# A change to a kernel

A Trainium2 kernel in raw Bass for eight cores. Each change is traced through the code before it is run; then its result is given, and at the end why.

## The inputs

From the reference program:

~~~python
D_MODEL = 2048
BATCH = 4
SEQ = 2048
DEPTH = 1
DEC_BATCH = 128
DEC_SEQ = 8
D_MIX = 2 * D_MODEL
GATE_WIDTH = D_MIX // 2
GATE_HEADS = 16
GATE_HEAD_DIM = GATE_WIDTH // GATE_HEADS
CHUNK = 128
SSM_WIDTH = D_MIX - GATE_WIDTH
SSM_HEAD_DIM = 64
SSM_HEADS = SSM_WIDTH // SSM_HEAD_DIM
SSM_GROUPS = 4
SSM_STATE = 128
SSM_CONV = 4
SSM_CHUNK = 128
SSM_CONV_DIM = SSM_WIDTH + 2 * SSM_GROUPS * SSM_STATE
IN_DIM = 2 * GATE_WIDTH + SSM_WIDTH + SSM_CONV_DIM + SSM_HEADS
D_FF = 11 * D_MODEL // 4
FFN_CONV = 3
EPS = 1e-6
def setup_inputs(seed: int = 0) -> dict:
    key = jax.random.key(seed)
    ks = jax.random.split(key, 32)
    nrm = jax.random.normal
    f32 = jnp.float32
    dt0 = jnp.exp(jax.random.uniform(ks[12], (DEPTH, SSM_HEADS), f32, np.log(1e-3), np.log(1e-1)))
    return {
        "x_prompt": nrm(ks[0], (BATCH, SEQ, D_MODEL), f32),
        "x_sample": nrm(ks[1], (DEC_BATCH, DEC_SEQ, D_MODEL), f32),
        "state_ssm": 0.1 * nrm(ks[2], (DEPTH, DEC_BATCH, SSM_HEADS, SSM_HEAD_DIM, SSM_STATE), f32),
        "state_ssm_conv": nrm(ks[3], (DEPTH, DEC_BATCH, SSM_CONV - 1, SSM_CONV_DIM), f32),
        "state_ffn_conv": nrm(ks[4], (DEPTH, DEC_BATCH, FFN_CONV - 1, 2 * D_FF), f32),
        "norm_mix_pre": 1.0 + 0.1 * nrm(ks[5], (DEPTH, D_MODEL), f32),
        "w_in": nrm(ks[6], (DEPTH, D_MODEL, IN_DIM), f32) * D_MODEL ** -0.5,
        "gate_ln_g": 1.0 + 0.1 * nrm(ks[7], (DEPTH, GATE_WIDTH), f32),
        "gate_ln_b": 0.01 * nrm(ks[8], (DEPTH, GATE_WIDTH), f32),
        "gate_w_s": nrm(ks[9], (DEPTH, GATE_HEADS, CHUNK, CHUNK), f32) * CHUNK ** -0.5,
        "gate_b_s": 1.0 + 0.1 * nrm(ks[10], (DEPTH, GATE_HEADS, CHUNK), f32),
        "ssm_conv_w": nrm(ks[11], (DEPTH, SSM_CONV, SSM_CONV_DIM), f32) * SSM_CONV ** -0.5,
        "ssm_conv_b": 0.01 * nrm(ks[13], (DEPTH, SSM_CONV_DIM), f32),
        "ssm_dt_bias": dt0 + jnp.log(-jnp.expm1(-dt0)),
        "ssm_a_log": jnp.log(jax.random.uniform(ks[14], (DEPTH, SSM_HEADS), f32, 1.0, 16.0)),
        "ssm_d": 1.0 + 0.1 * nrm(ks[15], (DEPTH, SSM_HEADS), f32),
        "ssm_norm_w": 1.0 + 0.1 * nrm(ks[16], (DEPTH, SSM_WIDTH), f32),
        "w_out": nrm(ks[17], (DEPTH, D_MIX, D_MODEL), f32) * D_MIX ** -0.5,
        "norm_mix_post": 1.0 + 0.1 * nrm(ks[18], (DEPTH, D_MODEL), f32),
        "norm_ffn_pre": 1.0 + 0.1 * nrm(ks[19], (DEPTH, D_MODEL), f32),
        "ffn_w_up": nrm(ks[20], (DEPTH, D_MODEL, 2 * D_FF), f32) * D_MODEL ** -0.5,
        "ffn_conv_w": nrm(ks[21], (DEPTH, FFN_CONV, 2 * D_FF), f32) * FFN_CONV ** -0.5,
        "ffn_conv_b": 0.01 * nrm(ks[22], (DEPTH, 2 * D_FF), f32),
        "ffn_w_down": nrm(ks[23], (DEPTH, D_FF, D_MODEL), f32) * D_FF ** -0.5,
        "norm_ffn_post": 1.0 + 0.1 * nrm(ks[24], (DEPTH, D_MODEL), f32),
    }
~~~

## The kernel

This version passes the check below. Parts that the changes do not touch are left out, as marked.

~~~python
import contextlib
import numpy as np
import concourse.bass as bass
import concourse.mybir as mybir
from concourse.bass_utils import run_bass_kernel_spmd
F32 = mybir.dt.float32
BF16 = mybir.dt.bfloat16
AF = mybir.ActivationFunctionType
ALU = mybir.AluOpType
D = 2048
DFF = 5632
EPS = 1e-6
NEG = -30000.0
NSLOT = 4
ADD, SUB, MUL, MAX, POW = ALU.add, ALU.subtract, ALU.mult, ALU.max, ALU.pow
# ... lines 16 to 24 left out
WCOL = {"A": [(0, 512)], "B": [(0, 321), (321, 321)]}
# ... lines 26 to 28 left out
DCH = {"A": [(0, 510)], "B": [(0, 321), (321, 321)]}
PIECES = {"L1": [(0, 256), (256, 256)], "L2": [(512, 256), (768, 256)], "A": [(5, 256), (261, 256)],
# ... lines 31 to 33 left out
def mk(base, free):
    d0 = list(base.ap)[0]
    return bass.AP(base.tensor, base.offset, [[d0[0], d0[1]]] + [[s, c] for (s, c) in free])
class Sig:
# ... lines 38 to 42 left out
    def ev(self, *key):
        self.n += 1
        self.at[key] = self.n
        return 1
    def dma(self, *key):
        self.n += 16
        self.at[key] = self.n
        return 16
    def of(self, *key):
        return self.at[key] if self.strict else self.at.get(key, 1)
# ... lines 53 to 70 left out
def emit(nc, tables, strict):
# ... lines 72 to 75 left out
    def outp(name, shape):
        return nc.dram_tensor(name, list(shape), F32, kind="ExternalOutput").ap()
# ... lines 78 to 81 left out
    sstT = inp("sstT", [16, 128, 2048])
# ... lines 83 to 92 left out
    wsT_d = {"p": inp("wsTp", [128, 2048]), "s": inp("wsTs", [128, 2048])}
# ... lines 94 to 103 left out
    cvx_d = nc.dram_tensor("cvx", [2, 128, 2048], F32, kind="Internal").ap()
# ... lines 105 to 116 left out
    onesb = sb("onesb", [128, 128], BF16)
# ... lines 118 to 120 left out
    selj = sb("selj", [128, 16])
    c2048 = sb("c2048", [128, 128])
    c512 = sb("c512", [128, 128])
# ... lines 124 to 127 left out
    ps = es.enter_context(nc.psum_tensor("psum", [128, 8, 512], F32))
# ... lines 129 to 137 left out
    nmp, nfp, lng, lnb, snw, dpair, nmo, nfo = (vec[:, i, :] for i in range(8))
    dtb, alog = (h32[:, i, :] for i in range(2))
    def place(at, name, shape, dt=F32):
        with contextlib.ExitStack() as st:
            if at > 0:
                alloc(st, "pad", [128, int(at * 512)], BF16)
            return alloc(st, name, shape, dt)
# ... lines 145 to 188 left out
    mix = {"A": place(24.5, "mix", [128, 32, 514], BF16), "B": place(40.5, "mix", [128, 32, 642], BF16)}
    MO = {"A": 0, "B": 2}
    xs = {"A": place(57, "xs", [128, 16, 514], BF16), "B": place(89, "xs", [128, 16, 640], BF16)}
    BT = {"A": place(73.25, "BT", [128, 4, 514], BF16), "B": place(109, "BT", [128, 4, 640], BF16)}
    CT = {"A": place(77.5, "CT", [128, 4, 514], BF16), "B": place(114, "CT", [128, 4, 640], BF16)}
# ... lines 194 to 199 left out
    gv = {"A": place(89, "gv", [128, 5, 2048], BF16), "B": place(141.5, "gv", [128, 5, 2048], BF16)}
# ... lines 201 to 214 left out
    gst = place(119.5, "gst", [128, 5, 8])
    selp = {"A": place(156, "selp", [128, 16, 128], BF16), "B": place(50.5, "selp", [128, 16, 128], BF16)}
    xdtdS = place(8, "xdtdS", [128, 2048], BF16)
    BtS = place(19.5, "BtS", [128, 512], BF16)
    Ej = place(162.75, "Ej", [128, 16, 32])
    daj = place(147, "daj", [128, 16, 32])
    GT = {"A": fit([(148, 160), (57, 81.5)], ("wst", [128, 2048], F32), ("Q", [128, 16, 128], F32),
                   ("wsTp", [128, 16, 128], BF16), ("gu0", [128, 640], F32), ("gu1", [128, 640], F32),
                   ("t2", [128, 640], F32)),
          "B": fit([(0, 8), (89, 114), (81.5, 89), (20.5, 24.5), (32.5, 40.5), (14, 18.5)], ("Q", [128, 16, 128], F32),
                   ("EpS", [128, 4, 512], F32), ("wsTp", [128, 16, 128], BF16), ("wsTs", [128, 16, 128], BF16),
                   ("sj0", [128, 1024], F32), ("sj1", [128, 1024], F32), ("Btm", [128, 512], BF16),
# ... lines 227 to 232 stand in the diff
    mo = {"A": place(57, "mo", [128, 16, 512]), "B": place(89, "mo", [128, 16, 642])}
    CH = {"A": {"sq": [place(19.5, "sqw", [128, 512]), place(21.5, "sqw", [128, 512])], "acc": place(12, "accw", [128, 512]),
                "rs": place(24.5, "rsw", [128, 512]), "xr": [place(28.5 + 2 * i, "xr", [128, 512]) for i in range(4)]},
          "B": {"sq": [place(129.5, "sqw", [128, 642]), place(132.0625, "sqw", [128, 642])],
                "acc": place(134.625, "accw", [128, 642]), "rs": place(137.1875, "rsw", [128, 642]),
# ... lines 238 to 244 left out
    FI = {"A": {"sq": [place(141 + 2 * i, "sqf", [128, 510]) for i in range(2)], "acc": place(145, "accf", [128, 510]),
                "rs": place(147, "rsf", [128, 510]), "x1": [place(133 + 2 * i, "x1r", [128, 510]) for i in range(4)]},
          "B": {"sq": [place(137 + 2.5625 * i, "sqf", [128, 642]) for i in range(2)], "acc": place(142.25, "accf", [128, 642]),
# ... lines 248 to 262 left out
    st_in = [sig("st_in%d" % i) for i in range(4)]
    st_out = [sig("st_out%d" % i) for i in range(4)]
    misc_out = sig("misc_out")
    cvx_out = sig("cvx_out")
    cv_out = [sig("cv_out%d" % i) for i in range(2)]
    mm = sig("gemm_done")
    sx = sig("small_mm_done")
    ae = sig("act_evac")
    aq = sig("act_step")
    de = sig("dve_evac")
    dq = sig("dve_step")
    po = sig("pool_step")
    wfree = tables.setdefault("wfree", {})
# ... lines 276 to 289 left out
    wcur = [0]
    def pe_w(pe):
        j = wcur[0]
        pe.wait_ge(wload[j % NSLOT].h, wload[j % NSLOT].of(j))
        wcur[0] += 1
        return wslot[j % NSLOT]
# ... lines 296 to 302 left out
    def pb(*key):
        return ps[:, bank_of[key], :]
    def pe_bank(pe, nb, *freed):
        b = ring["n"] % nb
        ring["n"] += 1
        if b in ring["free"]:
            s, key = ring["free"][b]
            pe.wait_ge(s.h, s.of(*key))
        ring["free"][b] = (freed[0], freed[1:])
        bank_of[freed[1:]] = b
        return ps[:, b, :]
# ... lines 314 to 387 left out
        for c0, n in runs:
# ... lines 389 to 393 left out
    def pe_lite_T(pe, g, u):
# ... lines 395 to 401 left out
        dst = bf(ps[:, 6, 0:256])
# ... lines 403 to 423 left out
    def pe_lite(pe, g):
        pe_dt(pe, g)
        for u in range(20):
            if u % 2 == 0:
                W = pe_w(pe)
# ... lines 429 to 443 left out
    def pe_xmain(pe, g):
# ... lines 445 to 447 left out
        for u in range(24):
            if u % 2 == 0:
                W = pe_w(pe)
# ... lines 451 to 459 left out
    def pe_z(pe, g):
        for c in range(16):
            if c % 2 == 0:
                W = pe_w(pe)
            for ck, (c0, n, o0) in enumerate(ZCH[g]):
                bk = pe_bank(pe, 4, de, "z", g, c, ck)
# ... lines 466 to 503 left out
    def pe_vunit(pe, g, b, i, Wa, Wb):
        if g == "A":
            h, c0 = (h7, 0) if i == 4 else (hA, 5 + 128 * i)
        else:
            h, c0 = hB, 3 + 128 * i
        bk = pe_bank(pe, 1, de, "vraw", g, b, i)
        for k in range(16):
            W = Wa if k < 8 else Wb
            o = pe.matmul(bk, h[:, k, c0:c0 + 128], W[:, (k % 8) * 512:(k % 8 + 1) * 512], start=(k == 0), stop=(k == 15))
        o.then_inc(mm.h, mm.ev("v", g, b, i))
    def pe_ssd(pe, g):
# ... lines 515 to 536 left out
        def front(s):
            i, q = s // 4, s % 4
            t0, kd = tcol(g, i), skind(g, i)
# ... lines 540 to 546 left out
            for k in (2 * q, 2 * q + 1):
# ... lines 548 to 553 left out
                bk = ps[:, 3 + k % 2, :]
# ... lines 555 to 602 left out
        def mean(s):
# ... lines 604 to 611 left out
        for s in range(nstep + 2):
# ... lines 613 to 627 left out
            if s >= 2:
                mean(s - 2)
# ... lines 630 to 632 left out
    def pe_gate(pe, g):
        t = GT[g]
        pe.wait_ge(de.h, de.of("D", g, 4 * SSDT[g] - 1))
        pe.wait_ge(de.h, de.of("Stadd", g, 15))
        pe.wait_ge(aq.h, aq.of("ln", "rst", g, 15))
        if g == "B":
            for q in range(4):
                if q >= 2:
                    pe.wait_ge(ae.h, ae.of("EpS", q - 2))
                for b in range(4):
                    h = 8 * q + 2 * b
                    o = pe.matmul(ps[:, 6 + q % 2, b * 128:(b + 1) * 128], selp[g][:, h // 2, :], csT[:, 4, :])
                o.then_inc(sx.h, sx.ev("RpS", q))
        def rows():
# ... lines 647 to 656 stand in the diff
                pe.wait_ge(de.h, de.of("Q", g, 15))
                pe.wait_ge(dq.h, dq.of("nrmv", g))
                pe.wait_ge(aq.h, aq.of("nrm", g, 4))
            else:
                pe.wait_ge(de.h, de.of("t2", g, h - 1))
            for i in range(4):
                pe.matmul(ps[:, 4, i * 128:(i + 1) * 128], gv[g][:, i, h * 128:(h + 1) * 128], t["wsTp"][:, h, :])
            if g == "A":
                o = pe.matmul(ps[:, 5, 0:2], gv[g][:, 4, h * 128:(h + 1) * 128], t["wsTp"][:, h, 126:128])
            else:
                o = pe.matmul(ps[:, 5, 0:128], gv[g][:, 4, h * 128:(h + 1) * 128], t["wsTs"][:, h, :])
            o.then_inc(sx.h, sx.ev("gs", g, h))
        for h in range(16):
            if h % 2 == 0:
                W = pe_w(pe)
            for ck, (c0, n, o0) in enumerate(ZCH[g]):
                bk = pe_bank(pe, 4 if g == "A" else 3, ae, "gu", g, h, ck)
                for k in range(16):
                    kk = (h % 2) * 16 + k
# ... lines 676 to 683 stand in the diff
                rows()
# ... lines 685 to 703 stand in the diff
        yo = ps[:, 3, 0:64]
        pe.wait_ge(aq.h, aq.of("sjb", n))
        if n == 0:
            pe.wait_ge(ae.h, ae.of("EpS", 3))
        if n >= 1:
            pe.wait_ge(de.h, de.of("yoj", n - 1))
        for b in range(8):
            bb = 8 * hf + b
            o = pe.matmul(yo[:, b * 8:(b + 1) * 8], t["sjb%d" % (n % 2)][:, b * 128:(b + 1) * 128],
                          CT["B"][:, bb // 4, 512 + 8 * j:520 + 8 * j])
        o.then_inc(sx.h, sx.ev("yoj", n))
        if hf == 0:
            pe.wait_ge(dq.h, dq.of("Btm", j))
        for r in range(2):
            q = 2 * hf + r
            if n:
                pe.wait_ge(de.h, de.of("sn", n - 1, r))
            pe.matmul(ps[:, 6 + r, :], t["Btm"][:, q * 128:(q + 1) * 128], xdtdS[:, q * 512:(q + 1) * 512]
# ... lines 722 to 741 stand in the diff
    def pe_chain_mean(pe, g, which):
        if (which, g) == ("x", "A"):
            pe.wait_ge(po.h, po.of("accx", 15))
        else:
            pe.wait_ge(dq.h, dq.of("acc", which, g))
        acc = FI[g]["acc"] if which == "f" else CH[g]["acc"]
        cols = DCH[g] if which == "f" else WCOL[g]
        for ck, (c0, n) in enumerate(cols):
            if which == "x":
                pe.wait_ge(aq.h, aq.of("rs", "m", g))
            o = pe.matmul(ps[:, CB + ck, 0:n], c2048[:, :], acc[:, c0:c0 + n])
        o.then_inc(sx.h, sx.ev("mean", which, g))
    CB = 6
    def pe_up(pe, g):
        h = h2[g]
        for c in range(44):
            W = pe_w(pe)
            for z in range(2):
                for ck, (c0, n, o0, npr, s) in enumerate(UCH[g]):
                    bk = pe_bank(pe, 6, de, "fconv", g, c, z, ck)
# ... lines 762 to 777 left out
    def pe_down(pe, g):
        for f in range(16):
            bk = [pe_bank(pe, 6, ae, "fo", g, f, ck) for ck in range(len(DCH[g]))]
            for half in range(2):
                W = pe_w(pe)
# ... lines 783 to 837 left out
        before = None if first else (("L1", 0) if (g, p) == ("L2", 0) else norm_before(g, p))
# ... lines 839 to 855 left out
        for c0, n, src in parts:
# ... lines 857 to 859 left out
        a.activation(out, out, AF.Exp, scale=-0.5).then_inc(aq.h, aq.ev(*key))
# ... lines 861 to 867 left out
    def act_chain_rs(a, g, which):
        a.wait_ge(sx.h, sx.of("mean", which, g))
        dst = CH[g]["acc"] if (which, g) == ("x", "A") else (FI[g]["rs"] if which == "f" else CH[g]["rs"])
# ... lines 871 to 884 left out
        a.activation(e1, e1, AF.Exp, scale=-1.0).then_inc(aq.h, aq.ev())
        a.wait_ge(aq.h, aq.n)
        a.activation(e1, e1, AF.Ln, bias=1.0).then_inc(aq.h, aq.ev("sp", g))
# ... lines 888 to 913 left out
    def act_silu(a, g, u):
# ... lines 915 to 933 left out
        else:
            dst = BT[g] if c < 20 else CT[g]
# ... lines 936 to 1005 left out
    def act_ssd(a, g):
# ... lines 1007 to 1021 left out
        def sq(s):
# ... lines 1023 to 1032 left out
        def rst(s):
# ... lines 1034 to 1037 left out
        for s in range(nstep + 3):
            i, q = s // 4, s % 4
            if s < nstep:
# ... lines 1041 to 1061 left out
                if i < 4:
# ... lines 1063 to 1066 left out
                    a.activation(m["Ep%d" % (s % 2)][:, :], ps[:, 6, :], AF.Exp).then_inc(ae.h, ae.ev("Ep", g, s))
            if 2 <= s < 18:
                sq(s - 2)
            if 3 <= s < 19:
                rst(s - 3)
            if q == 0 and 1 <= i <= 4:
                gelus(i - 1)
            if 1 <= s <= 12:
                a.wait_ge(de.h, de.of("Stadd", g, s - 1))
                p = (s - 1) % 4
                a.copy(Sb[:, p * 512:(p + 1) * 512], St[:, p * 512:(p + 1) * 512]).then_inc(aq.h, aq.ev("Sb", g, s + 3))
    def act_gate(a, g):
        t = GT[g]
        ln_exp(a)
        if g == "B":
            for q in range(4):
                a.wait_ge(sx.h, sx.of("RpS", q))
                if q == 0:
                    a.wait_ge(de.h, de.of("D", g, 19))
                ln_exp(a)
                a.activation(t["EpS"][:, q, :], ps[:, 6 + q % 2, :], AF.Exp).then_inc(ae.h, ae.ev("EpS", q))
# ... lines 1088 to 1103 stand in the diff
            if h >= 2:
                a.wait_ge(de.h, de.of("mixg", g, h - 2))
            table(a, "gelu_and_others")
            a.activation(t["gu%d" % (h % 2)][:, o0:o0 + n], pb("gu", g, h, ck)[:, 0:n], AF.Gelu
                         ).then_inc(ae.h, ae.ev("gu", g, h, ck))
        def sjb(n):
            a.wait_ge(st_in[n % 4].h, st_in[n % 4].of(n))
            if n >= 2:
                a.wait_ge(sx.h, sx.of("yoj", n - 2))
# ... lines 1113 to 1132 stand in the diff
            for q in range(4):
                a.wait_ge(sx.h, sx.of("mean", g, 16 + q))
                if q == 0:
                    ln_exp(a)
                act_rs(a, t["EpS"][:, q, 0:128], [(0, 128, ps[:, 7, 0:128])], 4 * EPS, "rst", g, 16 + q)
    def act_wout(a, g):
        ch = CH[g]
# ... lines 1140 to 1156 stand in the diff
        ch = CH[g]
        a.wait_ge(po.h, po.of("x1", g, f))
        if f == 0:
            a.wait_ge(aq.h, aq.of("rs", "m", g))
        elif f <= 2:
            a.wait_ge(dq.h, dq.of("accw", g, 13 + f))
# ... lines 1163 to 1166 left out
        dst = ch["sq"][f % 2] if f else ch["acc"]
        a.activation(dst[:, :], mo[g][:, f, :], AF.Square).then_inc(aq.h, aq.ev("sqx", g, f))
    def act_up(a, g):
        for c in range(44):
# ... lines 1171 to 1175 left out
            for z in range(2):
                ch = c + 44 * z
                for ck, (c0, n, o0, npr, s) in enumerate(UCH[g]):
# ... lines 1179 to 1182 left out
                    a.activation(fa[q][z][:, o0:o0 + w], pb("fconv", g, c, z, ck)[:, 2:2 + w], AF.Identity,
                                 bias=fcw[:, ch, 3:4], scale=fcw[:, ch, 2:3]).then_inc(aq.h, aq.ev("ftap0", g, c, z, ck))
# ... lines 1185 to 1190 left out
    def act_down(a, g):
# ... lines 1192 to 1196 left out
        for f in range(16):
            for ck, (c0, n) in enumerate(DCH[g]):
                a.wait_ge(mm.h, mm.of("fo", g, f, ck))
                bk = pb("fo", g, f, ck)[:, 0:n]
# ... lines 1201 to 1203 left out
                dst = fi["sq"][f % 2] if f else fi["acc"]
# ... lines 1205 to 1255 left out
    def dve_nout(v, g, p, k0, k1):
        c0, w = PIECES[g][p]
# ... lines 1258 to 1279 left out
        elif g in ("A", "B"):
# ... lines 1281 to 1285 left out
    def dve_taps(v, g, u):
# ... lines 1287 to 1290 left out
        bk = psf[:, region["tap", g, c]:region["tap", g, c] + lead + npr + (128 if s else 0)]
# ... lines 1292 to 1402 left out
        v.tensor_tensor(t[:, :, :], xs["A"][:, :, 0:2], mk(dpair, [(1, 16), (0, 2)]), MUL).then_inc(dq.h, dq.ev())
# ... lines 1404 to 1410 left out
        v.tensor_tensor(y[:, :, :], y[:, :, :], mix["A"][:, 16:32, 0:2], MUL).then_inc(dq.h, dq.ev())
# ... lines 1412 to 1416 left out
        v.tensor_tensor(mix["A"][:, 16:32, 0:2].rearrange("p (g b) t -> p g b t", g=4),
                        y[:, :, :].rearrange("p (g b) t -> p g b t", g=4),
                        mk(m7["rs"][:, 0, :], [(2, 4), (0, 4), (1, 2)]), MUL).then_inc(dq.h, dq.ev("halo"))
# ... lines 1420 to 1506 left out
    def dve_gate(v, g):
        t = GT[g]
        v.wait_ge(dq.h, dq.of("gs", g, 3, 4))
        for i in range(5):
            v.bn_aggr(gst[:, i, 0:2], gs[:, i, :, :].rearrange("p a b -> p (a b)")).then_inc(dq.h, dq.ev("gvar", g))
# ... lines 1512 to 1517 stand in the diff
                v.tensor_tensor(t["wsTp"][:, 8 * r:8 * r + 8, :], mk(t["wst"][:, r * 1024:(r + 1) * 1024], [(128, 8), (1, 128)]),
                                mk(Umat["p"], [(0, 8), (1, 128)]), MUL).then_inc(dq.h, dq.ev("wsl", g, r))
        else:
# ... lines 1521 to 1527 stand in the diff
        for i in range(3):
# ... lines 1529 to 1540 stand in the diff
        def mixg(h):
            v.wait_ge(sx.h, sx.of("gs", g, h))
            if h:
                v.wait_ge(de.h, de.of("mixg", g, h - 1))
            o1 = 2 if g == "A" else 0
            v.scalar_tensor_tensor(t2[:, o1:o1 + 512].rearrange("p (i t) -> p i t", t=128),
                                   ps[:, 4, :].rearrange("p (i t) -> p i t", t=128), lng[:, h:h + 1],
                                   mk(t["Q"][:, h, :], [(0, 4), (1, 128)]), MUL, ADD)
            if g == "A":
                o = v.scalar_tensor_tensor(t2[:, 0:2], ps[:, 5, 0:2], lng[:, h:h + 1], t["Q"][:, h, 126:128], MUL, ADD)
            else:
                o = v.scalar_tensor_tensor(t2[:, 512:640].rearrange("p (j t) -> p j t", t=8),
                                           ps[:, 5, 0:128].rearrange("p (j t) -> p j t", t=8), lng[:, h:h + 1],
                                           mk(t["Q"][:, h, 0:8], [(0, 16), (1, 8)]), MUL, ADD)
            o.then_inc(de.h, de.ev("t2", g, h))
            v.wait_ge(de.h, de.n)
# ... lines 1557 to 1581 stand in the diff
        if g == "A":
            v.wait_ge(de.h, de.n)
# ... lines 1584 to 1592 stand in the diff
                f = 4 * q + b
                o = v.scalar_tensor_tensor(mix[g][:, 16 + f, 514:642], M["B"]["ysS"][:, q, b * 128:(b + 1) * 128],
                                           snw[:, f:f + 1], t["EpS"][:, q, 0:128], MUL, MUL)
            o.then_inc(dq.h, dq.ev("yout", g, 16 + q))
    def dve_accw(v, g, f):
        v.wait_ge(ae.h, ae.of("mo", g, f, len(WCOL[g]) - 1))
        if f:
            if f > 1:
                v.wait_ge(dq.h, dq.of("accw", g, f - 1))
            a = CH[g]["acc"]
            v.tensor_tensor(a[:, :], a[:, :], CH[g]["sq"][f % 2][:, :], ADD).then_inc(dq.h, dq.ev("accw", g, f))
            if f == 15:
                dq.at["acc", "m", g] = dq.n
    def pool_accx(pl, f):
        pl.wait_ge(aq.h, aq.of("sqx", "A", f))
        if f:
            if f > 1:
                pl.wait_ge(po.h, po.of("accx", f - 1))
            a = CH["A"]["acc"]
            pl.tensor_tensor(a[:, :], a[:, :], CH["A"]["sq"][f % 2][:, :], ADD).then_inc(po.h, po.ev("accx", f))
# ... lines 1613 to 1618 left out
            v.tensor_tensor(a[:, :], a[:, :], CH[g]["sq"][f % 2][:, :], ADD).then_inc(dq.h, dq.ev("accx", g, f))
# ... lines 1620 to 1630 left out
        v.scalar_tensor_tensor(h2["A"][:, f, :], x1A[f % 4][:, :], nfp[:, f:f + 1], CH["A"]["acc"][:, :], MUL, MUL
                               ).then_inc(dq.h, dq.ev("h2", "A", f))
# ... lines 1633 to 1635 left out
            v.tensor_copy(h2["B"][:, :, 0:2], h2["A"][:, :, 510:512])
        v.scalar_tensor_tensor(h2["B"][:, f, 2:644], mo["B"][:, f, :], nfp[:, f:f + 1], CH["B"]["rs"][:, :], MUL, MUL
                               ).then_inc(dq.h, dq.ev("h2", "B", f))
# ... lines 1639 to 1657 left out
    def dve_up(v, g):
# ... lines 1659 to 1661 left out
        def taps(c, z):
            ch = c + 44 * z
            ac = fa[c % 2][z]
            w = lambda kk: fcw[:, ch, kk:kk + 1]
            for ck, (c0, n, o0, npr, s) in enumerate(UCH[g]):
                bk = pb("fconv", g, c, z, ck)
# ... lines 1668 to 1717 left out
                v.tensor_tensor(a[:, :], a[:, :], FI[g]["sq"][f % 2][:, :], ADD).then_inc(dq.h, dq.ev("accf", g, f))
# ... lines 1719 to 1730 left out
                v.tensor_tensor(fo["B"][:, f, :], fo["B"][:, f, :], FI["B"]["x1"][f % 6][:, :], ADD
                                ).then_inc(dq.h, dq.ev("y", "B", f))
# ... lines 1733 to 1848 left out
    def pool_ssd(pl, g):
# ... lines 1850 to 1852 left out
        def decayed(s):
            i, q = s // 4, s % 4
            pl.wait_ge(de.h, de.of("xdt", g, s))
            if i == 4:
                if q == 0:
                    pl.wait_ge(sx.h, sx.of("yo", g, 15))
                dst = xdtdS[:, q * 512:(q + 1) * 512]
            else:
                if s >= 2:
                    pl.wait_ge(sx.h, sx.of("st", g, s - 2))
                dst = m["xdtd%d" % (s % 2)][:, :]
# ... lines 1864 to 1872 left out
        def gated(s):
# ... lines 1874 to 1876 left out
            pl.tensor_tensor(y[:, :], y[:, :], m["Ep%d" % (s % 2)][:, :], ADD).then_inc(po.h, po.ev("yadd", g, s))
            pl.wait_ge(po.h, po.n)
            y4 = y[:, :].rearrange("p (b t) -> p b t", t=128)
            pl.tensor_tensor(y4, y4, mix[g][:, 16 + 4 * q:20 + 4 * q, 2 + 128 * i:130 + 128 * i], MUL
# ... lines 1881 to 1888 left out
    def pool_gate(pl, g):
        t = GT[g]
        def sje(n):
            j, hf = n // 2, n % 2
            d = t["sj%d" % (n % 4)]
            pl.wait_ge(aq.h, aq.of("sjb", n))
# ... lines 1895 to 1908 stand in the diff
                pl.tensor_tensor(y, y, t["EpS"][:, q, :], ADD).then_inc(po.h, po.ev())
                pl.wait_ge(po.h, po.n)
                y4 = y.rearrange("p (b t) -> p b t", t=128)
                pl.tensor_tensor(y4, y4, mix["B"][:, 16 + 4 * q:20 + 4 * q, 514:642], MUL
                                 ).then_inc(po.h, po.ev("ysz", "B", 16 + q))
    def pool_wout(pl, g):
        for f in range(16):
            pool_load(pl)
            if g == "B" and 7 <= f < 15:
# ... lines 1918 to 1922 left out
                pl.tensor_tensor(b[:, 0, :], b[:, 0, :], b[:, 2, :], ADD).then_inc(po.h, po.ev("cv", r))
# ... lines 1924 to 1966 left out
    def sp_x(s, g, p):
# ... lines 1968 to 1976 left out
        for k in range(4):
            s.dma_start(out=XT[g, p][:, 4 * k:4 * k + 4, 0:w],
                        in_=src[:, 4 * k * w:(4 * k + 4) * w].rearrange("p (a b) -> p a b", b=w)
                        ).then_inc(x_in[p % 2][k].h, x_in[p % 2][k].dma(g, p))
    def sp_after(s, st):
# ... lines 1982 to 1987 stand in the diff
        s.dma_start(out=cstage[:, :, :].rearrange("p a b -> p (a b)"), in_=cst_d[:, :]).then_inc(const_in.h, const_in.dma("all"))
        sp_x(s, "L1", 1)
        for g, b in (("L2", "L1"), ("A", "L2")):
            for p in range(2):
                s.wait_ge(dq.h, dq.of("hT", b, p))
                sp_x(s, g, p)
        s.wait_ge(aq.h, aq.of("silu", "A", 15))
        s.dma_start(out=GT["A"]["wst"][:, :], in_=wsT_d["p"][:, :]).then_inc(ws_in[0].h, ws_in[0].dma("A"))
        sp_after(s, "sA")
        s.dma_start(out=GT["A"]["Q"][:, :, :].rearrange("p a b -> p (a b)"), in_=bsp_d[:, :]).then_inc(q_in.h, q_in.dma("A"))
# ... lines 1998 to 2003 left out
        s.dma_start(out=sconv[:, :, :], in_=sconvT[:, :, :]).then_inc(aux_in.h, aux_in.dma("sconv"))
        s.wait_ge(mm.h, mm.of("mo", "A", 15, 0))
        for f in range(20):
            if f < 16:
                if f >= 4:
                    s.wait_ge(po.h, po.of("x1", "A", f - 4))
                s.dma_start(out=CH["A"]["xr"][f % 4][:, :], in_=xres["A"][f, :, :]
                            ).then_inc(xr_in[f % 4].h, xr_in[f % 4].dma("x1", "A", f))
            if f >= 4:
                s.wait_ge(po.h, po.of("x1", "A", f - 4))
                s.dma_start(out=x1d["A"][f - 4, :, :], in_=mo["A"][:, f - 4, :]).then_inc(x1_out.h, x1_out.dma("A", f - 4))
        s.wait_ge(de.h, de.of("tap", "B", 15))
        s.dma_start(out=o_sconv_s[:, :, :], in_=sconv[:, :, :]).then_inc(misc_out.h, misc_out.dma("sconv"))
        s.dma_start(out=o_sconv_p[:, :, :], in_=hist_s[:, :, :]).then_inc(misc_out.h, misc_out.dma("sconv"))
        s.wait_ge(de.h, de.of("Stadd", "B", 15))
        s.dma_start(out=o_sst_p[:, :], in_=St[:, :]).then_inc(misc_out.h, misc_out.dma("sst"))
# ... lines 2020 to 2041 stand in the diff
                s.dma_start(out=o_sst_s[m // 2, :, (m % 2) * 1024:(m % 2 + 1) * 1024], in_=t["sj%d" % (m % 4)][:, :]
                            ).then_inc(st_out[m % 4].h, st_out[m % 4].dma(m))
        s.wait_ge(sx.h, sx.of("gs", "B", 15))
        s.wait_ge(sx.h, sx.of("sn", 31, 1))
        s.wait_ge(x1_out.h, x1_out.of("A", 15))
        for f in range(16):
            if f >= 4:
# ... lines 2049 to 2054 stand in the diff
                    s.wait_ge(cv_out[r % 2].h, cv_out[r % 2].of(r - 2))
                for x, src in ((0, cvx_d[r // 4, :, (r % 4) * 512:(r % 4 + 1) * 512]), (1, lnrep_d[0, r % 4, :, :]),
                               (2, lnrep_d[1, r % 4, :, :])):
                    s.dma_start(out=cvs[r % 2][:, x, :], in_=src).then_inc(cv_in[r % 2].h, cv_in[r % 2].dma(r))
            if 1 <= r <= 8:
                k = r - 1
                s.wait_ge(po.h, po.of("cv", k))
                s.dma_start(out=o_cv["ps"[k // 4]][:, k % 4, :], in_=cvs[k % 2][:, 0, :]
                            ).then_inc(cv_out[k % 2].h, cv_out[k % 2].dma(k))
        s.wait_ge(dq.h, dq.of("h2", "A", 15))
        for f in range(19):
            if f < 16:
                if f >= 3:
                    s.wait_ge(po.h, po.of("x1", "B", f - 3))
                s.dma_start(out=CH["B"]["xr"][f % 3][:, :], in_=xres["B"][f, :, :]
                            ).then_inc(xr_in[f % 3].h, xr_in[f % 3].dma("x1", "B", f))
            if f >= 3:
                s.wait_ge(po.h, po.of("x1", "B", f - 3))
                s.dma_start(out=x1d["B"][f - 3, :, :], in_=mo["B"][:, f - 3, :]).then_inc(x1_out.h, x1_out.dma("B", f - 3))
        s.wait_ge(x1_out.h, x1_out.of("B", 15))
        s.wait_ge(dq.h, dq.of("h2", "B", 15))
        s.dma_start(out=fcv[:, :, :], in_=fconvT[:, :, :]).then_inc(aux_in.h, aux_in.dma("fconv"))
# ... lines 2077 to 2142 left out
def kernel(x_prompt, x_sample, state_ssm, state_ssm_conv, state_ffn_conv,
# ... lines 2144 to 2148 left out
    A = lambda a: np.ascontiguousarray(np.asarray(a, dtype=f))
# ... lines 2150 to 2157 left out
    wsTp = A(ws.transpose(2, 0, 1).reshape(128, 2048))
# ... lines 2159 to 2175 left out
    wv = w_in0[:, 2048:4096].reshape(2, 8, 128, 4, 512).transpose(3, 0, 2, 1, 4).reshape(8, 128, 4096)
    up = np.asarray(ffn_w_up[0], f)
    w_upb = np.concatenate([blocked(up[:, :DFF], 128), blocked(up[:, DFF:], 128)], axis=2)
    common = dict(w_in=blocked(w_in0[:, :9216], 256), w_v=A(wv),
                  w_dt=A(w_in0[:, 9216:].reshape(16, 128, 32).transpose(1, 0, 2).reshape(128, 512)),
                  w_out=blocked(w_out[0], 128), w_up=A(w_upb), w_down=blocked(ffn_w_down[0], 128, 2),
                  wsTp=wsTp, wsTs=A(wsTs.reshape(128, 2048)),
# ... lines 2183 to 2189 left out
    for core in range(8):
# ... lines 2191 to 2226 left out
    for core in range(8):
# ... lines 2228 to 2247 left out
~~~

## The check

Each version is built for the chip and then run in the instruction-level simulator with its race detector on. The run must end, and the outputs must be finite and agree with the reference within bounds. A version can fail by a data race, a semaphore race, a deadlock, NaN or inf, wrong values, a read of memory that it has not written, or a refusal by the build. The simulator fills memory that was never written with NaN and refuses most reads of bytes that still belong to an earlier tile. The race detector takes semaphore waits and drains, with what follows from them, as order. Queue order serves between TensorE's matmuls and transposes, except in the row-tile case below; on another engine it does not order a compute instruction's write after an earlier compute instruction's read, whatever the distance. It also counts as data races, when nothing orders them, two engines on one PSUM bank and 32-partition quadrant, reads included; two matmuls from different row tiles of one tiling mode into one bank and quadrant; and two Pool instructions in which different Q7 cores both read or both write the same 16 partitions, the cores being counted from each operand's start partition. A wait on an engine's compute instruction covers its earlier compute instructions. Most reads of SBUF or PSUM bytes last written under another tensor's name are refused, padding included.

## Change 1, to the kernel above

~~~diff
--- before.py
+++ after.py
@@ -227,6 +227,7 @@
                    ("sj2", [128, 1024], F32), ("sj3", [128, 1024], F32),
                    ("gu0", [128, 640], F32), ("gu1", [128, 640], F32), ("sjb0", [128, 1024], BF16),
                    ("t2", [128, 640], F32), ("sjb1", [128, 1024], BF16))}
+    wv = [place(43.0625 + 4 * r, "wv", [128, 1024]) for r in range(4)]
     cvs = [place(6 * i, "cvs", [128, 3, 512]) for i in range(2)]
     hx = place(162.5, "hx", [128, 16, 3], BF16)
     mixt = place(162.625, "mixt", [128, 32, 2], BF16)
@@ -647,10 +648,10 @@
             pe.wait_ge(dq.h, dq.of("ws", g))
             pe.wait_ge(q_in.h, q_in.of(g))
             for r in range(4):
-                if g == "B" and r == 2:
-                    pe.wait_ge(ae.h, ae.of("EpS", 3))
+                if r >= 2:
+                    pe.wait_ge(de.h, de.of("Q", g, 4 * r - 5))
                 for h in range(4 * r, 4 * r + 4):
-                    o = pe.matmul(ps[:, 4 + r, (h % 4) * 128:(h % 4 + 1) * 128], onesb[:, :], t["wsTp"][:, h, :])
+                    o = pe.matmul(ps[:, 4 + r % 2, (h % 4) * 128:(h % 4 + 1) * 128], onesb[:, :], t["wsTp"][:, h, :])
                 o.then_inc(sx.h, sx.ev("rows", g, r))
         def spatial(h):
             if h == 0:
@@ -676,8 +677,8 @@
                     o = pe.matmul(bk[:, 0:n], W[:, kk * 128:(kk + 1) * 128], H[g][:, k, c0:c0 + n],
                                   start=(k == 0), stop=(k == 15))
                 o.then_inc(mm.h, mm.ev("gu", g, h, ck))
-                if g == "B" and h >= 2:
-                    pe_states(pe, h - 2, ck)
+                if g == "B":
+                    pe_states(pe, h, ck)
             if h % 2 == 1:
                 pe_wdone()
             if h == 1:
@@ -685,19 +686,17 @@
             if h >= 1:
                 spatial(h - 1)
         spatial(15)
-        if g == "B":
-            for j in (14, 15):
-                for hf in range(2):
-                    pe_states(pe, j, hf)
-            pe.wait_ge(de.h, de.of("sn", 31, 1))
-            for q in range(4):
-                pe.wait_ge(aq.h, aq.of("sq", g, 16 + q))
-                if q:
-                    pe.wait_ge(aq.h, aq.of("ln", "rst", g, 15 + q))
-                for b in range(4):
-                    o = pe.matmul(ps[:, 7, 0:128], c512[:, :], t["EpS"][:, q, b * 128:(b + 1) * 128],
-                                  start=(b == 0), stop=(b == 3))
-                o.then_inc(sx.h, sx.ev("mean", g, 16 + q))
+    def pe_sample_mean(pe):
+        t = GT["B"]
+        pe.wait_ge(de.h, de.of("sn", 31, 1))
+        for q in range(4):
+            pe.wait_ge(aq.h, aq.of("sq", "B", 16 + q))
+            if q:
+                pe.wait_ge(aq.h, aq.of("ln", "rst", "B", 15 + q))
+            for b in range(4):
+                o = pe.matmul(ps[:, 7, 0:128], c512[:, :], t["EpS"][:, q, b * 128:(b + 1) * 128],
+                              start=(b == 0), stop=(b == 3))
+            o.then_inc(sx.h, sx.ev("mean", "B", 16 + q))
     def pe_states(pe, j, hf):
         t = GT["B"]
         n = 2 * j + hf
@@ -722,20 +721,32 @@
                       ).then_inc(sx.h, sx.ev("sn", n, r))
     def pe_wout(pe, g):
         pe.wait_ge(de.h, de.of("mixg", g, 14))
-        for f in range(16):
+        def unit(f, ck, W):
+            c0, n = WCOL[g][ck]
+            bk = pe_bank(pe, 4, ae, "mo", g, f, ck)
+            for i in range(32):
+                k = (i + 16) % 32
+                if f == 0 and ck == 0 and k == 15:
+                    pe.wait_ge(de.h, de.of("mixg", g, 15))
+                o = pe.matmul(bk[:, 0:n], W[:, k * 128:(k + 1) * 128], mix[g][:, k, c0:c0 + n], start=(i == 0), stop=(i == 31))
+            o.then_inc(mm.h, mm.ev("mo", g, f, ck))
+        if g == "B":
+            pe.wait_ge(dq.h, dq.of("mixcp"))
+            pe.wait_ge(de.h, de.of("yoj", 31))
+            j0 = wcur[0]
+            W = []
+            for f in range(4):
+                W.append(pe_w(pe))
+                unit(f, 0, W[f])
+            pe_sample_mean(pe)
+            pe.wait_ge(dq.h, dq.of("yout", g, 19))
+            for f in range(4):
+                unit(f, 1, W[f])
+                wfree[j0 + f] = mm.n
+        for f in range(4 if g == "B" else 0, 16):
             W = pe_w(pe)
-            for ck, (c0, n) in enumerate(WCOL[g]):
-                bk = pe_bank(pe, 4, ae, "mo", g, f, ck)
-                for k in range(32):
-                    if f == 0 and ck == 0 and k == 15:
-                        pe.wait_ge(de.h, de.of("mixg", g, 15))
-                        if g == "B":
-                            pe.wait_ge(dq.h, dq.of("mixcp"))
-                    if g == "B" and f == 0 and ck == 0 and k == 16:
-                        pe.wait_ge(dq.h, dq.of("yout", g, 19))
-                    o = pe.matmul(bk[:, 0:n], W[:, k * 128:(k + 1) * 128], mix[g][:, k, c0:c0 + n],
-                                  start=(k == 0), stop=(k == 31))
-                o.then_inc(mm.h, mm.ev("mo", g, f, ck))
+            for ck in range(len(WCOL[g])):
+                unit(f, ck, W)
             pe_wdone()
             if g == "A" and f % 5 == 4:
                 pe_norm(pe, "B", f // 5)
@@ -1088,16 +1099,17 @@
         a.wait_ge(dq.h, dq.of("gvar", g))
         act_rs(a, gst[:, :, 6], [(0, 5, gst[:, :, 1])], EPS, "grs", g)
         a.wait_ge(dq.h, dq.of("gst", g))
-        if g == "B":
-            for r in range(4):
-                i = 3 + r // 2
-                a.wait_ge(dq.h, dq.of("wsl", g, r))
-                a.activation(t["sj%d" % r][:, :], gv[g][:, i, (r % 2) * 1024:(r % 2 + 1) * 1024], AF.Identity,
-                             bias=gst[:, i, 7:8], scale=gst[:, i, 6:7]).then_inc(aq.h, aq.ev("cvn", r))
-            a.wait_ge(aq.h, aq.n)
-        for i in (3, 4):
-            a.activation(gv[g][:, i, :], gv[g][:, i, :], AF.Identity, bias=gst[:, i, 7:8], scale=gst[:, i, 6:7]
-                         ).then_inc(aq.h, aq.ev("nrm", g, i))
+        def normal():
+            if g == "B":
+                for r in range(4):
+                    i = 3 + r // 2
+                    a.wait_ge(dq.h, dq.of("wsl", g, r))
+                    a.activation(wv[r][:, :], gv[g][:, i, (r % 2) * 1024:(r % 2 + 1) * 1024], AF.Identity,
+                                 bias=gst[:, i, 7:8], scale=gst[:, i, 6:7]).then_inc(aq.h, aq.ev("cvn", r))
+                a.wait_ge(aq.h, aq.n)
+            for i in (3, 4):
+                a.activation(gv[g][:, i, :], gv[g][:, i, :], AF.Identity, bias=gst[:, i, 7:8], scale=gst[:, i, 6:7]
+                             ).then_inc(aq.h, aq.ev("nrm", g, i))
         def gelu(h, ck):
             c0, n, o0 = ZCH[g][ck]
             a.wait_ge(mm.h, mm.of("gu", g, h, ck))
@@ -1113,20 +1125,16 @@
             elif n == 1:
                 a.wait_ge(sx.h, sx.of("RpS", 3))
             a.copy(t["sjb%d" % (n % 2)][:, :], t["sj%d" % (n % 4)][:, :]).then_inc(aq.h, aq.ev("sjb", n))
+        if g == "A":
+            normal()
         for h in range(16):
-            gelu(h, 0)
-            if g == "B" and h >= 2:
-                sjb(2 * h - 2)
-            gelu(h, 1)
-            if g == "B":
-                if h == 1:
-                    sjb(0)
-                    sjb(1)
-                elif h >= 2:
-                    sjb(2 * h - 1)
+            for ck in range(2):
+                if g == "B":
+                    sjb(2 * h + ck)
+                gelu(h, ck)
+            if g == "B" and h == 0:
+                normal()
         if g == "B":
-            sjb(30)
-            sjb(31)
             for q in range(4):
                 a.wait_ge(po.h, po.of("ysz", g, 16 + q))
                 a.activation(t["EpS"][:, q, :], M["B"]["ysS"][:, q, :], AF.Square).then_inc(aq.h, aq.ev("sq", g, 16 + q))
@@ -1140,17 +1148,23 @@
         if g == "B":
             for i in range(4):
                 a.wait_ge(st_out[i].h, st_out[i].of(28 + i))
-        for f in range(16):
+        def evac(f, ck):
+            c0, n = WCOL[g][ck]
+            a.wait_ge(mm.h, mm.of("mo", g, f, ck))
+            bk = pb("mo", g, f, ck)[:, 0:n]
+            a.copy(mo[g][:, f, c0:c0 + n], bk)
+            if f >= 3 and ck == 0:
+                a.wait_ge(dq.h, dq.of("accw", g, f - 2))
+            dst = ch["sq"][f % 2] if f else ch["acc"]
+            a.activation(dst[:, c0:c0 + n], bk, AF.Square).then_inc(ae.h, ae.ev("mo", g, f, ck))
+        if g == "B":
+            for f, ck in ((0, 0), (1, 0), (2, 0), (0, 1), (1, 1), (3, 0), (2, 1), (3, 1)):
+                evac(f, ck)
+        for f in range(4 if g == "B" else 0, 16):
             if g == "A" and f in (5, 10, 15):
                 act_nrs(a, "B", f // 5 - 1)
-            for ck, (c0, n) in enumerate(WCOL[g]):
-                a.wait_ge(mm.h, mm.of("mo", g, f, ck))
-                bk = pb("mo", g, f, ck)[:, 0:n]
-                a.copy(mo[g][:, f, c0:c0 + n], bk)
-                if f >= 3 and ck == 0:
-                    a.wait_ge(dq.h, dq.of("accw", g, f - 2))
-                dst = ch["sq"][f % 2] if f else ch["acc"]
-                a.activation(dst[:, c0:c0 + n], bk, AF.Square).then_inc(ae.h, ae.ev("mo", g, f, ck))
+            for ck in range(len(WCOL[g])):
+                evac(f, ck)
             if g == "A" and f % 5 < 4 and f < 15:
                 act_nsq(a, "B", f // 5, f % 5)
     def act_sqx(a, g, f):
@@ -1512,6 +1526,24 @@
         mean = gst[:, :, 0]
         v.wait_ge(aq.h, aq.of("grs", g))
         v.scalar_tensor_tensor(gst[:, :, 7], mean, -1.0, gst[:, :, 6], MUL, MUL).then_inc(dq.h, dq.ev("gst", g))
+        def states(j, hf):
+            n = 2 * j + hf
+            if hf == 0:
+                if n:
+                    v.wait_ge(sx.h, sx.of("sn", n - 1, 1))
+                v.tensor_scalar(t["Btm"][:, :], BtS[:, :], selj[:, j:j + 1], None, MUL).then_inc(dq.h, dq.ev("Btm", j))
+            v.wait_ge(sx.h, sx.of("yoj", n))
+            e = mk(t["EpS"][:, 2 * hf, 8 * j:8 * j + 8], [(128, 8), (1, 8)])
+            v.tensor_tensor(e, ps[:, 3, 0:64].rearrange("p (b t) -> p b t", t=8), e, MUL
+                            ).then_inc(de.h, de.ev("yoj", n))
+            v.wait_ge(po.h, po.of("sje", n))
+            for r in range(2):
+                d = t["sj%d" % (n % 4)][:, r * 512:(r + 1) * 512]
+                v.wait_ge(sx.h, sx.of("sn", n, r))
+                v.tensor_tensor(d, d, ps[:, 6 + r, :], ADD).then_inc(de.h, de.ev("sn", n, r))
+        if g == "B":
+            states(0, 0)
+            states(0, 1)
         if g == "A":
             for r in range(2):
                 v.wait_ge(ws_in[0].h, ws_in[0].of(g))
@@ -1521,7 +1553,7 @@
             for r in range(4):
                 kd = "ps"[r // 2]
                 v.wait_ge(ws_in[r].h, ws_in[r].of(g))
-                v.tensor_tensor(t["wsT" + kd][:, 8 * (r % 2):8 * (r % 2) + 8, :], mk(t["sj%d" % r][:, :], [(128, 8), (1, 128)]),
+                v.tensor_tensor(t["wsT" + kd][:, 8 * (r % 2):8 * (r % 2) + 8, :], mk(wv[r][:, :], [(128, 8), (1, 128)]),
                                 mk(Umat[kd], [(0, 8), (1, 128)]), MUL).then_inc(dq.h, dq.ev("wsl", g, r))
         dq.at["ws", g] = dq.n
         v.wait_ge(dq.h, dq.of("gst", g))
@@ -1529,12 +1561,13 @@
             v.tensor_scalar(gv[g][:, i, :], gv[g][:, i, :], gst[:, i, 6:7], gst[:, i, 7:8], MUL, ADD
                             ).then_inc(dq.h, dq.ev("nrmv", g))
         if g == "B":
-            v.tensor_copy(mix["B"][:, :, 0:2], mixt[:, :, :]).then_inc(dq.h, dq.ev("mixcp"))
+            states(1, 0)
+            states(1, 1)
         v.wait_ge(q_in.h, q_in.of(g))
         for h in range(16):
             if h % 4 == 0:
                 v.wait_ge(sx.h, sx.of("rows", g, h // 4))
-            v.scalar_tensor_tensor(t["Q"][:, h, :], ps[:, 4 + h // 4, (h % 4) * 128:(h % 4 + 1) * 128], lnb[:, h:h + 1],
+            v.scalar_tensor_tensor(t["Q"][:, h, :], ps[:, 4 + h // 4 % 2, (h % 4) * 128:(h % 4 + 1) * 128], lnb[:, h:h + 1],
                                    t["Q"][:, h, :], MUL, ADD).then_inc(de.h, de.ev("Q", g, h))
         W = XOUT[g]
         t2 = t["t2"]
@@ -1557,25 +1590,13 @@
             v.wait_ge(ae.h, ae.of("gu", g, h, 1))
             v.tensor_tensor(mix[g][:, h, MO[g]:MO[g] + W], t2[:, 0:W], t["gu%d" % (h % 2)][:, 0:W], MUL
                             ).then_inc(de.h, de.ev("mixg", g, h))
-        def states(j, hf):
-            n = 2 * j + hf
-            if hf == 0:
-                if n:
-                    v.wait_ge(sx.h, sx.of("sn", n - 1, 1))
-                v.tensor_scalar(t["Btm"][:, :], BtS[:, :], selj[:, j:j + 1], None, MUL).then_inc(dq.h, dq.ev("Btm", j))
-            v.wait_ge(sx.h, sx.of("yoj", n))
-            e = mk(t["EpS"][:, 2 * hf, 8 * j:8 * j + 8], [(128, 8), (1, 8)])
-            v.tensor_tensor(e, ps[:, 3, 0:64].rearrange("p (b t) -> p b t", t=8), e, MUL
-                            ).then_inc(de.h, de.ev("yoj", n))
-            v.wait_ge(po.h, po.of("sje", n))
-            for r in range(2):
-                d = t["sj%d" % (n % 4)][:, r * 512:(r + 1) * 512]
-                v.wait_ge(sx.h, sx.of("sn", n, r))
-                v.tensor_tensor(d, d, ps[:, 6 + r, :], ADD).then_inc(de.h, de.ev("sn", n, r))
         for h in range(16):
             if g == "B" and h >= 2:
-                states(h - 2, 0)
-                states(h - 2, 1)
+                states(h, 0)
+                states(h, 1)
+            if g == "B" and h == 3:
+                v.wait_ge(cvx_out.h, cvx_out.of("all"))
+                v.tensor_copy(mix["B"][:, :, 0:2], mixt[:, :, :]).then_inc(dq.h, dq.ev("mixcp"))
             if h >= 1:
                 mixg(h - 1)
         mixg(15)
@@ -1584,9 +1605,6 @@
             v.tensor_copy(mixt[:, :, :], mix["A"][:, :, 512:514]).then_inc(dq.h, dq.ev())
             v.tensor_copy(hx[:, :, :], hA[:, :, 514:517]).then_inc(dq.h, dq.ev("hx"))
             return
-        for j in (14, 15):
-            for hf in range(2):
-                states(j, hf)
         for q in range(4):
             v.wait_ge(aq.h, aq.of("rst", g, 16 + q))
             for b in range(4):
@@ -1895,14 +1913,12 @@
             pl.tensor_tensor(h64(d[:, :]), h64(d[:, :]), per_head(Ej[:, j, 16 * hf:16 * hf + 16], 16), MUL
                              ).then_inc(po.h, po.ev("sje", n))
         for h in range(16):
-            if g == "B" and h >= 2:
-                sje(2 * h - 4)
-                sje(2 * h - 3)
+            if g == "B":
+                sje(2 * h)
+                sje(2 * h + 1)
             if h % 2 == 1:
                 pool_load(pl)
         if g == "B":
-            for n in range(28, 32):
-                sje(n)
             pl.wait_ge(de.h, de.of("yoj", 31))
             for q in range(4):
                 y = M["B"]["ysS"][:, q, :]
@@ -1982,6 +1998,9 @@
         n = STAGES.index(st) + 1
         for k in ("pe", "act", "dve", "pool"):
             s.wait_ge(fin[k].h, n)
+    def sp_state(s, n):
+        s.dma_start(out=GT["B"]["sj%d" % (n % 4)][:, :], in_=sstT[n // 2, :, n % 2 * 1024:(n % 2 + 1) * 1024]
+                    ).then_inc(st_in[n % 4].h, st_in[n % 4].dma(n))
     def sync_prog(s):
         sp_x(s, "L1", 0)
         s.dma_start(out=cpk[:, :], in_=cpk_d[:, :]).then_inc(const_in.h, const_in.dma("all"))
@@ -2020,22 +2039,26 @@
         t = GT["B"]
         sp_after(s, "sB")
         for r in range(4):
-            s.dma_start(out=t["sj%d" % r][:, :], in_=wsT_d["ps"[r // 2]][:, (r % 2) * 1024:(r % 2 + 1) * 1024]
+            if r == 1:
+                s.wait_ge(sx.h, sx.of("RpS", 3))
+            s.dma_start(out=wv[r][:, :], in_=wsT_d["ps"[r // 2]][:, (r % 2) * 1024:(r % 2 + 1) * 1024]
                         ).then_inc(ws_in[r].h, ws_in[r].dma("B"))
+            if r == 0:
+                sp_state(s, 0)
+                sp_state(s, 1)
         s.wait_ge(misc_out.h, misc_out.of("sst"))
         s.dma_start(out=t["Q"][:, :, :].rearrange("p a b -> p (a b)"), in_=bsp_d[:, :]).then_inc(q_in.h, q_in.dma("B"))
-        for r in range(4):
-            s.wait_ge(aq.h, aq.of("cvn", r))
-            s.dma_start(out=cvx_d[r // 2, :, (r % 2) * 1024:(r % 2 + 1) * 1024], in_=t["sj%d" % r][:, :]
-                        ).then_inc(cvx_out.h, cvx_out.dma("all"))
-        s.wait_ge(cvx_out.h, cvx_out.of("all"))
-        for n in range(34):
-            j, hf = n // 2, n % 2
-            if n < 32:
-                if n >= 4:
-                    s.wait_ge(st_out[n % 4].h, st_out[n % 4].of(n - 4))
-                s.dma_start(out=t["sj%d" % (n % 4)][:, :], in_=sstT[j, :, hf * 1024:(hf + 1) * 1024]
-                            ).then_inc(st_in[n % 4].h, st_in[n % 4].dma(n))
+        sp_state(s, 2)
+        sp_state(s, 3)
+        for n in range(2, 34):
+            if n == 5:
+                for r in range(4):
+                    s.wait_ge(aq.h, aq.of("cvn", r))
+                    s.dma_start(out=cvx_d[r // 2, :, (r % 2) * 1024:(r % 2 + 1) * 1024], in_=wv[r][:, :]
+                                ).then_inc(cvx_out.h, cvx_out.dma("all"))
+            if 4 <= n < 32:
+                s.wait_ge(st_out[n % 4].h, st_out[n % 4].of(n - 4))
+                sp_state(s, n)
             if n >= 2:
                 m = n - 2
                 s.wait_ge(de.h, de.of("sn", m, 1))
@@ -2049,6 +2072,7 @@
                 s.wait_ge(dq.h, dq.of("h2", "A", f - 4))
             s.dma_start(out=x1A[f % 4][:, :], in_=x1d["A"][f, :, :]).then_inc(xr_in[f % 4].h, xr_in[f % 4].dma("h2", f))
         s.wait_ge(de.h, de.of("mixg", "B", 15))
+        s.wait_ge(cvx_out.h, cvx_out.of("all"))
         for r in range(10):
             if r < 8:
                 if r >= 2:
~~~

### Trace

1. Hunks in order.
 - `wv`: four [128,1024] F32 tiles at 43.0625 + 4r KiB.
 - `rows()`: PSUM banks 4–7 become 4 and 5, with a new wait on `("Q", g, 4r-5)`.
 - `pe_gate`: `pe_states(pe, h, ck)` now runs from h=0, and the tail moves to `pe_sample_mean`.
 - `pe_wout`: k runs 16..31, 0..15. For B four `(f,0)` units run first, then the means, then the `yout 19` wait, then four `(f,1)` units.
 - `act_gate`: `normal()` is deferred past h=0 for B, and `sjb` moves up. `act_wout`: a listed evacuation order for B.
 - `dve_gate`: `states` is shifted, `mixcp` moves to h==3 behind `cvx_out`, and Q reads banks 4/5.
 - `pool_gate`: `sje(2h)`, `sje(2h+1)`.
 - Sync: `sp_state`, the `wv` loads, cvx stores at n==5, and a late wait on `cvx_out`.

2. Where does `wv` sit? It covers 43.0625..59.0625 KiB. `mix["B"]` starts at 40.5 with rows of 642*2 = 1284 B, so `wv` covers bytes 2624..19008 of it, rows 2 to 14. `selp["B"]` is 50.5..54.5, touched by `wv[1]` (47.0625..51.0625) and `wv[2]`. The loads for r>=1 follow `s.wait_ge(sx.h, sx.of("RpS", 3))`, the last matmuls that read `selp`. `wv[0]` ends at 47.0625, below it. Other tiles of the earlier stage in this range are in left-out lines; `sp_after(s, "sB")` precedes the loads.

3. Who overwrites `wv`? `mixg(0)` and `mixg(1)` write rows 0 and 1, bytes 0..2567, below 2624. `mixg(2)` comes at DVE h=3, after `v.wait_ge(cvx_out.h, cvx_out.of("all"))`. The stores behind that wait on `cvn`, and each `cvn` waits on `wsl`, so DVE's own reads of `wv` are ordered too. `mixcp`, which writes columns 0:2 of every row, follows the same wait.

4. `rows()` banks. r=0 takes bank 4 and r=1 bank 5. r=2 waits for Q 3, the last DVE read of r=0; r=3 waits for Q 7. Bank 4 is then free for r=2. DVE reads `4 + h // 4 % 2`: h=8 gives bank 4, h=12 gives bank 5. `spatial(0)` waits for Q 15 before it writes bank 4. Banks 6 and 7 hold only RpS, then `sn`; n=0 waits for EpS 3. Consistent.

5. Can the shifted states lock? At h=0 ACT runs `sjb(0)`, `gelu(0,0)`, `sjb(1)`, `gelu(0,1)`, `normal()`. `sjb(0)` needs the state load issued right after `wv[0]`. DVE runs `states(0,*)`, then `wsl`, which frees `normal()`. PE h=1 needs `sjb(2)`, after `normal()`; state 2 is loaded with no cvx wait. At h=2 `gelu(2,0)` waits for `mixg(0)`, which DVE does at h=1. State 4 needs the store of state 0, issued at n=2; the `cvn` wait is at n=5, and `normal()` ran at h=0. DVE h=3 waits for those stores. No cycle appears. At the last trip h=15 gives n=30 and 31, so all 32 states run once.

6. `pe_wout` B on PE. Does `(f,0)` read unwritten sample columns? It reads columns 0:321, while the sample output is 514:642. Rows 16..31 in columns 0..320 come from earlier DVE work, covered by the `mixcp` and `mixg 14` waits. Bank 3 was `yo`, and the wait on `("yoj", 31)` covers its last DVE read. Units (0,0)..(3,0) take four ring banks, and `(f,1)` waits for their evacuations. Weights: `NSLOT` = 4 and four are held; `wfree[j0 + f] = mm.n` comes after `(f,1)`. The loader's lines are left out.

7. The accumulation squares on ACT: (3,0) writes `sq[1]`, last used by f=1. It waits for `accw 1`, which needs evacuation (1,1), and that stands before (3,0) in the list. (2,0) writes `sq[0]`, unread until then. This order closes.

8. What memory does the evacuation write, and when? `a.copy(mo[g][:, f, c0:c0 + n], bk)` with `mo["B"]` at 89 KiB, rows of 642*4 = 2568 B. `GT["B"]` is a fit into gaps (0,8), (89,114), ... in the order Q (8 KiB), EpS (8 KiB). Q fills (0,8), so EpS falls at 89..97. The body of `fit` is left out, but listed gap order gives this place, and the wait of `act_wout` on the `sj` stores agrees with `sj0` lying inside `mo`.

9. Who still reads EpS? DVE's last loop: `scalar_tensor_tensor(mix[g][:, 16 + f, 514:642], ..., t["EpS"][:, q, 0:128], MUL, MUL)` after rst 16+q. Those bytes are 89..89.5, 91..91.5, 93..93.5 and 95..95.5 KiB. Evacuation (0,0) writes 321*4 = 1284 B from 89, which covers the q=0 operand. (2,0) starts at 89 KiB + 5136 B = 94.016 and ends near 95.27, overlapping the q=3 operand.

10. What orders ACT's (0,0) and (2,0) after those reads? Formerly the first `mo` group waited at k==16 for `("yout", g, 19)`, so its `mm` event implied that DVE was done. Now that wait stands on PE after `pe_sample_mean`, and the `mm` events of (0,0)..(3,0) come before it. ACT waits only for `mm.of("mo", g, f, ck)` and `st_out` 28..31; those stores wait for `sn`, which DVE issues before `yout`. The `mean 19` wait carries PE's waits on sq, rst and `sn 31`, none on `yout`. The printed `act_wout` has no DVE wait before (3,0).

11. Can timing alone save it? After rst 19 ACT proceeds to (0,0), (1,0), (2,0), all already complete on PE, while DVE has only just been released by rst 19 for its four q=3 reads. The Trainium skill says engines run in parallel and meet only through semaphores. So the EpS read by DVE and the ACT write have no order. Evacuation (0,1) is safe, because its matmul follows the `yout 19` wait.

12. Weighing: the state pipeline and the `wv` overlay hold by the lines above. The early evacuation into `mo["B"]` over EpS lost its order against DVE's `yout` reads, and this holds on every schedule for a detector that takes only waits and drains, with what follows from them, as order between ACT and DVE. A data race is forecast as the first failure. The remaining doubt is the unseen `fit`.

Verdict before the run: it fails with a data race (chance of passing: 7 in 100).

### Result

The version failed with a data race.

~~~text
RaceCondition: Single-core race (core 0)
WRITE(t314_mo) without proper synchronization with prior op READ(t271_EpS) which is DVE instruction #1547, but this WRITE is only synchronized with DVE instructions through #1543.
Prior Instruction I-24113 : DVE TensorScalarPtr out=[dt.bfloat16@t100_mix_set+12712:[[20544, 128], [1, 128]]] in=[dt.float32@t200_ysS_set+384:[[2048, 128], [1, 128]], dt.float32@t6_cpk_set+707:[[1305, 128], [1, 1]], dt.float32@t271_EpS_set:[[2048, 128], [1, 128]]] op0=AluOpType.mult reverse0=False op1=AluOpType.mult reverse1=False apply_transpose=False is_tensor_scalar_addr=False is_scalar_tensor_tensor=True is_tensor_tensor_scan=False negate_second_output=False  update:S[dve_step]++1
Current Instruction I-19987 : ACT TensorCopy out=[dt.float32@t314_mo_set:[[10272, 128], [1, 321]]] in=[dt.float32@psum_set:[[4096, 128], [1, 321]]] 
~~~

## Trying a fix

Steps 8 to 10 of the trace already found this fault: DVE #1547, the yout q=0 multiply, reads `t271_EpS`, and ACT's evacuation (0,0) of 321 columns writes `t314_mo` over it, ordered only through #1543. ACT must wait for `yout` 19; the PE wait stays where the change put it.

~~~diff
--- before.py
+++ after.py
@@ -1149,4 +1149,5 @@
             for i in range(4):
                 a.wait_ge(st_out[i].h, st_out[i].of(28 + i))
+            a.wait_ge(dq.h, dq.of("yout", g, 19))
         def evac(f, ck):
             c0, n = WCOL[g][ck]
~~~

The wait stands before every evacuation of B, so all four `yout` reads of EpS and ysS precede ACT's writes. It closes no cycle: DVE needs only rst 16 to 19, which ACT finishes in `act_gate`, and the four early matmul groups own four banks, so PE reaches the means without an evacuation. The remaining risk is a second fault hidden by the first, likely in overlays of tiles whose lines are left out, such as the earlier writes of `Btm` and `sjb`. Chance of passing: 77 in 100.

The patched version passed the check.

The run confirms that the wait on `yout` 19 cures the race and that no second fault showed; the patched version was not run on a chip. The forecast's "all four `yout` reads" miscounts: four events cover sixteen multiplies, and #1547 is the last of the four at q=0. By step 9's placement, (0,0) needs only `yout` 16 for `EpS`, (1,0) touches no `EpS` bytes that are still to be read, and (2,0) needs `yout` 19. The single wait gives up evacuations (0,0) and (1,0) beside later `yout` work.

## Why change 1 failed

By the check's rule, only waits and drains, with what follows from them, give order between ACT and DVE. The passing kernel was protected by PE: before k = 16 of the first `mo` unit it waited on `("yout", g, 19)`, so each B `mo` event that ACT awaited implied that DVE had finished. The Trainium skill calls unsynced concurrent access to one memory a real hazard, so a chip is exposed too; whether timing would in fact hit it was not run.

The trace in hindsight. The forecast was right. Step 10 decided it, on the overlap of step 9. Step 4 is false in "Banks 6 and 7 hold only RpS, then `sn`": `pe_sample_mean` also writes bank 7 with `ps[:, 7, 0:128]`. This does not touch the finding. Step 8 placed `EpS` by guessing the left-out body of `fit`; the message settles that the two overlap, since it pairs `mo` with `EpS`, though it prints no address. Steps 2 and 6 rested partly on left-out lines, for the earlier tiles and the weight loader. The patched version passes, so the check raised nothing against the `wv` overlay, the bank reuse or the state pipeline of steps 2 to 7.

To carry over. When matmuls are moved ahead of a wait on one engine, list the other engines that got their order through the later events of that wait. Here, check each evacuation buffer that overlays a tile still read by a third engine.
